# A change to a kernel

A Trainium2 kernel in Tile for eight cores. Each change is traced through the code before it is run; then its result is given, and at the end why.

## The inputs

From the reference program:

~~~python
D_MODEL = 2048
BATCH = 1
SEQ = 512
DEPTH = 1
MIX_WIDTH = D_MODEL
CONV_CH = MIX_WIDTH // 2
CONV_GROUPS = 8
CONV_K = 31
GDN_HEAD_DIM = 128
GDN_V_HEADS = (MIX_WIDTH // 2) // GDN_HEAD_DIM
GDN_QK_HEADS = GDN_V_HEADS // 2
GDN_K_WIDTH = GDN_QK_HEADS * GDN_HEAD_DIM
GDN_V_WIDTH = GDN_V_HEADS * GDN_HEAD_DIM
SHORT_CONV_K = 4
CHUNK = 64
D_FF = ((8 * D_MODEL // 3 + 255) // 256) * 256
FFN_CONV_K = 3
EPS = 1e-6
IN_WIDTH = 2 * CONV_CH + 2 * GDN_K_WIDTH + 2 * GDN_V_WIDTH + 2 * GDN_V_HEADS
kernel_name = "hymba_style_conformer_conv_gated_deltanet_convffn"
_drawn_inputs = setup_float32
def setup_float32(seed: int = 0) -> dict:
    key = jax.random.key(0)
    ks = jax.random.split(key, 24)
    L = DEPTH
    def nrm(k, shape, scale):
        return jax.random.normal(k, shape, jnp.float32) * scale
    dt = jnp.exp(jax.random.uniform(ks[10], (L, GDN_V_HEADS), jnp.float32,
                                    np.log(1e-3).astype(np.float32), np.log(1e-1).astype(np.float32)))
    return {
        "x": nrm(ks[0], (BATCH, SEQ, D_MODEL), 1.0),
        "mix_norm_g": 1.0 + nrm(ks[1], (L, D_MODEL), 0.02),
        "w_in": nrm(ks[2], (L, D_MODEL, IN_WIDTH), D_MODEL ** -0.5),
        "conv_dw_w": nrm(ks[3], (L, CONV_K, CONV_CH), CONV_K ** -0.5),
        "conv_dw_b": nrm(ks[4], (L, CONV_CH), 0.02),
        "conv_ln_g": 1.0 + nrm(ks[5], (L, CONV_CH), 0.02),
        "conv_ln_b": nrm(ks[6], (L, CONV_CH), 0.02),
        "conv_pw_w": nrm(ks[7], (L, CONV_CH, CONV_CH), CONV_CH ** -0.5),
        "conv_pw_b": nrm(ks[8], (L, CONV_CH), 0.02),
        "gdn_conv_w": nrm(ks[9], (L, SHORT_CONV_K, 2 * GDN_K_WIDTH + GDN_V_WIDTH), SHORT_CONV_K ** -0.5),
        "gdn_a_log": jnp.log(jax.random.uniform(ks[11], (L, GDN_V_HEADS), jnp.float32, 1.0, 16.0)),
        "gdn_dt_bias": dt + jnp.log(-jnp.expm1(-dt)),
        "gdn_norm_g": 1.0 + nrm(ks[12], (L, GDN_HEAD_DIM), 0.02),
        "w_out": nrm(ks[13], (L, MIX_WIDTH, D_MODEL), MIX_WIDTH ** -0.5),
        "ffn_norm_g": 1.0 + nrm(ks[14], (L, D_MODEL), 0.02),
        "w_up": nrm(ks[15], (L, D_MODEL, 2 * D_FF), D_MODEL ** -0.5),
        "ffn_conv_w": nrm(ks[16], (L, FFN_CONV_K, D_FF), FFN_CONV_K ** -0.5),
        "ffn_conv_b": nrm(ks[17], (L, D_FF), 0.02),
        "w_down": nrm(ks[18], (L, D_FF, D_MODEL), D_FF ** -0.5),
        "final_norm_g": 1.0 + nrm(ks[19], (D_MODEL,), 0.02),
    }
def setup_float32(seed=0):
    import zlib
    import numpy as np
    out = dict(_drawn_inputs(seed))
    spreads = {}
    factors = {'mix_norm_g': 3.407,
     'conv_dw_b': 19.443,
     'conv_ln_g': 44.416,
     'conv_ln_b': 52.816,
     'conv_pw_b': 35.264,
     'gdn_norm_g': 7.378,
     'ffn_norm_g': 11.71,
     'ffn_conv_b': 16.857,
     'final_norm_g': 8.491}
    for name, (base, spread) in spreads.items():
        noise = np.random.default_rng([zlib.crc32(name.encode()), seed]).standard_normal(out[name].shape)
        drawn = base * np.exp(spread * noise) if base else spread * noise
        out[name] = __import__('jax').numpy.asarray(drawn.astype(out[name].dtype))
    for name, factor in factors.items():
        out[name] = (out[name] * factor).astype(out[name].dtype)
    return out
def setup_inputs():
    return {k: jnp.asarray(v).astype(jnp.bfloat16) for k, v in setup_float32(0).items()}
~~~

## The kernel

This version passes the check below. Parts that the changes do not touch are left out, as marked.

~~~python
from concourse import mybir
import concourse.bass as bass
BF = mybir.dt.bfloat16
F32 = mybir.dt.float32
I32 = mybir.dt.int32
ALU = mybir.AluOpType
ACTF = mybir.ActivationFunctionType
GRP = [list(range(8))]
EPS = 1e-6
AX8 = ("core_a", "core_b", "hbm")
def input_shard_spec():
    return {
        "ffn_norm_g": (None, AX8),
        "conv_dw_w": (None, None, AX8),
        "conv_dw_b": (None, AX8),
        "conv_ln_g": (None, AX8),
        "conv_ln_b": (None, AX8),
        "conv_pw_w": (None, None, AX8),
        "conv_pw_b": (None, AX8),
        "w_out": (None, None, AX8),
        "ffn_conv_w": (None, None, AX8),
        "ffn_conv_b": (None, AX8),
        "w_down": (None, AX8, None),
    }
def kernel(tc, ins, outs):
    nc = tc.nc
    out = outs[0]
    PE, DVE, ACT, POOL, SP = nc.tensor, nc.vector, nc.scalar, nc.gpsimd, nc.sync
    with tc.sbuf_pool(name="keep", bufs=1) as kp, tc.psum_pool(name="ps", bufs=1) as pp:
        mix_cm = tc.sbuf_pool(name="mix", bufs=1)
        mp = mix_cm.__enter__()
        def T(shape, dt=BF, name=None, pool=None, tag=None, bufs=None):
            kw = {}
            if tag is not None:
                kw["tag"] = tag
            if bufs is not None:
                kw["bufs"] = bufs
            return (pool or mp).tile(shape, dt, name=name, **kw)
        def PS(shape, dt=F32, name=None, tag="ps", bufs=4):
            return pp.tile(shape, dt, name=name, tag=tag, bufs=bufs)
        epst = T([128, 1], F32, name="epst", pool=kp)
        DVE.memset(epst[:], EPS)
        def rsqrt(dst, src, scale):
            n = dst.shape[0]
            ACT.activation(dst, src, ACTF.Ln, scale=scale, bias=epst[0:n])
            ACT.activation(dst, dst, ACTF.Exp, scale=-0.5)
        x = T([128, 4, 4, 512], name="x")
        xsrc = ins["x"][0].rearrange("(t p) (c d) -> p t c d", p=128, c=4)
        wkq = T([128, 16, 2, 128], name="wkq", tag="w0")
        win = ins["w_in"][0]
        pid = SP.partition_id()
        hp = pid // 2
        def ld_w(dst, off):
            SP.dma_start(out=dst, in_=win[:, off].rearrange("(k p) c -> p k c", p=128))
        prm1 = T([16, 128], name="prm1")
        ACT.dma_start(out=prm1[:], in_=ins["mix_norm_g"][0].rearrange("(r c) -> r c", c=128))
        for c in range(4):
            SP.dma_start(out=x[:, :, c, :], in_=xsrc[:, :, c, :])
            rows = slice(c * 512, (c + 1) * 512)
            SP.dma_start(out=wkq[:, 4 * c:4 * c + 4, 0, :],
                         in_=win[rows, bass.ds(hp * 128 + 2560, 128)].rearrange("(k p) c -> p k c", p=128))
            SP.dma_start(out=wkq[:, 4 * c:4 * c + 4, 1, :],
                         in_=win[rows, bass.ds(hp * 128 + 2048, 128)].rearrange("(k p) c -> p k c", p=128))
        wba = T([128, 16, 16], name="wba")
        ACT.dma_start(out=wba[:], in_=win[:, 5120:5136].rearrange("(k p) c -> p k c", p=128))
        prm2 = T([96, 128], name="prm2")
        POOL.memset(prm2[:], 0.0)
        pidg = ACT.partition_id()
        hpg = pidg // 2
        ACT.dma_start(out=prm2[0:31, :], in_=ins["conv_dw_w"][0])
        for i, nm in enumerate(["conv_dw_b", "conv_ln_g", "conv_ln_b", "conv_pw_b"]):
            ACT.dma_start(out=prm2[31 + i:32 + i, :], in_=ins[nm][:, :])
        ACT.dma_start(out=prm2[35:36, :], in_=ins["gdn_norm_g"][:, :])
        gw = ins["gdn_conv_w"][0]
        ACT.dma_start(out=prm2[36:40, :], in_=gw[:, bass.ds(hpg * 128, 128)])
        ACT.dma_start(out=prm2[40:44, :], in_=gw[:, bass.ds(hpg * 128 + 512, 128)])
        ACT.dma_start(out=prm2[44:48, :], in_=gw[:, bass.ds(pidg * 128 + 1024, 128)])
        ACT.dma_start(out=prm2[48:50, :], in_=ins["ffn_norm_g"][0].rearrange("(r c) -> r c", c=128))
        for w in range(3):
            ACT.dma_start(out=prm2[50 + 5 * w:55 + 5 * w, :],
                          in_=ins["ffn_conv_w"][0, w, 0:640].rearrange("(r c) -> r c", c=128))
        ACT.dma_start(out=prm2[65:70, :], in_=ins["ffn_conv_b"][0, 0:640].rearrange("(r c) -> r c", c=128))
        ACT.dma_start(out=prm2[70:73, 0:64], in_=ins["ffn_conv_w"][0, :, 640:704])
        ACT.dma_start(out=prm2[73:74, 0:64], in_=ins["ffn_conv_b"][:, 640:704])
        alog = T([128, 2, 8], name="alog")
        ACT.dma_start(out=alog[:, 0, :], in_=ins["gdn_a_log"][:, :].to_broadcast([128, 8]))
        ACT.dma_start(out=alog[:, 1, :], in_=ins["gdn_dt_bias"][:, :].to_broadcast([128, 8]))
        wag = T([128, 16, 2, 128], name="wag", tag="w1")
        ld_w(wag[:, :, 0, :], bass.ds(pid * 128, 128))
        ld_w(wag[:, :, 1, :], bass.ds(pid * 128 + 1024, 128))
        wvz = T([128, 16, 2, 128], name="wvz", tag="w2")
        ld_w(wvz[:, :, 0, :], bass.ds(pid * 128 + 3072, 128))
        ld_w(wvz[:, :, 1, :], bass.ds(pid * 128 + 4096, 128))
        xr = T([128, 4, 256], name="xr")
        SP.dma_start(out=xr[:], in_=ins["x"][0, :, bass.ds(pid * 256, 256)].rearrange("(t p) c -> p t c", p=128))
        wpw = T([128, 8, 128], name="wpw")
        SP.dma_start(out=wpw[:], in_=ins["conv_pw_w"][0].rearrange("(k p) c -> p k c", p=128))
        wo = T([128, 16, 256], name="wo", pool=kp)
        SP.dma_start(out=wo[:], in_=ins["w_out"][0].rearrange("(k p) c -> p k c", p=128))
        wup = T([128, 16, 2, 704], name="wup", pool=kp)
        for k in range(0, 16, 4):
            rows = slice(k * 128, (k + 4) * 128)
            for s in range(2):
                SP.dma_start(out=wup[:, k:k + 4, s, :],
                             in_=ins["w_up"][0, rows, bass.ds(pid * 704 + 5632 * s, 704)].rearrange(
                                 "(k p) c -> p k c", p=128))
        gfin = T([128, 256], name="gfin", pool=kp)
        for q in range(8):
            ACT.dma_start(out=gfin[q * 16:(q + 1) * 16, :],
                          in_=ins["final_norm_g"][q * 256:(q + 1) * 256].unsqueeze(0).to_broadcast([16, 256]))
        ii = T([128, 128], I32, name="ii")
        jj = T([128, 128], I32, name="jj")
        POOL.iota(ii[:], [[1, 128]], base=0, channel_multiplier=0)
        POOL.iota(jj[:], [[0, 128]], base=0, channel_multiplier=1)
        xo = T([128, 128], I32, name="xo")
        DVE.tensor_tensor(xo[:], ii[:], jj[:], ALU.bitwise_xor)
        iif = T([128, 128], F32, name="iif")
        jjf = T([128, 128], F32, name="jjf")
        xof = T([128, 128], F32, name="xof")
        DVE.tensor_copy(iif[:], ii[:])
        DVE.tensor_copy(jjf[:], jj[:])
        DVE.tensor_copy(xof[:], xo[:])
        identb = T([128, 128], name="identb", pool=kp)
        DVE.tensor_tensor(identb[:], iif[:], jjf[:], ALU.is_equal)
        identf = T([128, 128], F32, name="identf", pool=kp)
        DVE.tensor_tensor(identf[:], iif[:], jjf[:], ALU.is_equal)
        onesb = T([128, 128], name="onesb", pool=kp)
        DVE.memset(onesb[:], 1.0)
        onesf = T([128, 128], F32, name="onesf", pool=kp)
        DVE.memset(onesf[:], 1.0)
        uf = T([128, 128], F32, name="uf")
        DVE.tensor_tensor(uf[:], iif[:], jjf[:], ALU.is_ge)
        minc = T([128, 128], name="minc")
        DVE.tensor_tensor(minc[:], iif[:], jjf[:], ALU.is_ge)
        mstr = T([128, 128], name="mstr")
        DVE.tensor_tensor(mstr[:], jjf[:], iif[:], ALU.is_gt)
        yl = T([128, 128], F32, name="yl")
        DVE.tensor_tensor(yl[:], xof[:], mstr[:], ALU.mult)
# ... lines 139 to 144 left out
        cmat = T([128, 128], name="cmat")
        DVE.tensor_scalar(cmat[:], identf[:], -1.0 / 128, None, ALU.add)
        onesm = T([128, 128], name="onesm")
        DVE.memset(onesm[:], 1.0 / 128)
        bsum = T([128, 128], F32, name="bsum", pool=kp)
        xm = T([128, 128], I32, name="xm")
        DVE.tensor_scalar(xm[:], xo[:], 15, None, ALU.bitwise_and)
        xmf = T([128, 128], F32, name="xmf")
        DVE.tensor_copy(xmf[:], xm[:])
        DVE.tensor_scalar(bsum[:], xmf[:], 0.0, None, ALU.is_equal)
        pst = PS([128, 16], BF, name="pst")
        PE.transpose(pst[:], prm1[:], identb[0:16, 0:16])
        gmix = T([128, 16], F32, name="gmix")
        ACT.copy(gmix[:], pst[:])
        pst2 = PS([128, 96], BF, name="pst2")
        PE.transpose(pst2[:], prm2[:], identb[0:96, 0:96])
        prm = T([128, 96], F32, name="prm", pool=kp)
        DVE.tensor_copy(prm[:], pst2[:])
        def col(i):
            return prm[:, i:i + 1]
        dgk = T([128, 8, 128], name="dgk")
        for i in range(8):
            POOL.tensor_scalar(dgk[:, i, :], identb[:], col(36 + i), None, ALU.mult)
        dgw = T([128, 31, 128], name="dgw")
        wh = T([128, 31], F32, name="wh")
        DVE.tensor_scalar(wh[:], prm[:, 0:31], 0.5, None, ALU.mult)
        for i in range(31):
            POOL.tensor_scalar(dgw[:, i, :], identb[:], wh[:, i:i + 1], None, ALU.mult)
        dgv = T([128, 4, 128], name="dgv")
        for i in range(4):
            POOL.tensor_scalar(dgv[:, i, :], identb[:], col(44 + i), None, ALU.mult)
        xg = T([128, 16, 512], name="xg")
        ss = T([128, 4, 4], F32, name="ss")
        psk = PS([128, 512], name="psk", tag="acc", bufs=3)
        psq = PS([128, 512], name="psq", tag="acc", bufs=3)
        for c in range(4):
            for kk in range(4):
                k = 4 * c + kk
                px = PS([128, 4, 128], BF, name=f"px{k}")
                for t in range(4):
                    PE.transpose(px[:, t, :], x[:, t, c, kk * 128:(kk + 1) * 128], identb[:])
                if k % 2 == 0:
                    DVE.tensor_scalar(xg[:, k, :].rearrange("p (t f) -> p t f", t=4), px[:], gmix[:, k:k + 1], None, ALU.mult)
                else:
                    ACT.activation(xg[:, k, :].rearrange("p (t f) -> p t f", t=4), px[:], ACTF.Copy, scale=gmix[:, k:k + 1])
                PE.matmul(psk[:], wkq[:, k, 0, :], xg[:, k, :], start=(k == 0), stop=(k == 15))
                PE.matmul(psq[:], wkq[:, k, 1, :], xg[:, k, :], start=(k == 0), stop=(k == 15))
            for t in range(4):
                if t % 2 == 0:
                    junk = T([128, 512], name=f"junk{c}{t}", tag="junkd", bufs=2)
                    DVE.scalar_tensor_tensor(junk[:], x[:, t, c, :], 1.0, x[:, t, c, :], ALU.mult, ALU.mult,
                                             accum_out=ss[:, t, c:c + 1])
                else:
                    junk = T([128, 512], name=f"junk{c}{t}", tag="junka", bufs=2)
                    ACT.activation(junk[:], x[:, t, c, :], ACTF.Square, accum_out=ss[:, t, c:c + 1])
# ... lines 200 to 202 left out
        rsqrt(rst[:], sst[:], 1.0 / 2048)
        def row_bcast(dst_ps, colsrc):
            for c in range(4):
                dg = T([128, 128], F32, name="dgt", tag="dgt", bufs=4)
                DVE.tensor_scalar(dg[:], identf[:], colsrc(c), None, ALU.mult)
                PE.matmul(dst_ps[:, c * 128:(c + 1) * 128], onesf[:], dg[:], start=True, stop=True)
# ... lines 209 to 256 left out
        ef = T([128, 4, 4], F32, name="ef")
        ACT.activation(ef[:], fac[:], ACTF.Exp)
        eg = T([128, 512], name="eg")
        ACT.activation(eg[:], pgr[:], ACTF.Exp)
        dif = T([128, 512], F32, name="dif", tag="f32", bufs=5)
        for c in range(4):
# ... lines 263 to 265 left out
        dmx = T([128, 512], F32, name="dmx", tag="f32", bufs=5)
        DVE.tensor_scalar(dmx[:], dif[:], 0.0, None, ALU.max)
        dT = T([128, 4, 128], name="dT")
        ACT.activation(dT[:].rearrange("p c f -> p (c f)"), dmn[:], ACTF.Exp)
        dB = T([128, 4, 128], name="dB")
        for c in range(4):
            ACT.activation(dB[:, c, :], dmx[:, c * 128:(c + 1) * 128], ACTF.Exp, scale=-1.0, bias=lnb[:, c:c + 1])
        DVE.tensor_tensor(dT[:], dT[:], minc[:].unsqueeze(1).to_broadcast([128, 4, 128]), ALU.mult)
        def short_conv(psrc, dg, nm):
            buf = T([128, 515], name=f"cb{nm}")
            DVE.memset(buf[:, 0:3], 0.0)
            DVE.tensor_tensor(buf[:, 3:515], psrc[:], rsb[:], ALU.mult)
            pc = PS([128, 512], name=f"pc{nm}")
            for j in range(4):
                PE.matmul(pc[:], dg(j), buf[:, j:j + 512], start=(j == 0), stop=(j == 3))
            s = T([128, 512], name=f"s{nm}")
            ACT.activation(s[:], pc[:], ACTF.Silu)
            return s
        def l2n(s, nm, scale):
            sq = T([128, 512], name=f"sq{nm}", tag="SQ", bufs=2)
            DVE.tensor_tensor(sq[:], s[:], s[:], ALU.mult)
            pn = PS([128, 512], name=f"pn{nm}")
            PE.matmul(pn[:], onesb[:], sq[:], start=True, stop=True)
            r = T([128, 512], F32, name=f"r{nm}", tag="f32", bufs=5)
            rsqrt(r[:], pn[:], 1.0)
            n = T([128, 4, 128], name=f"n{nm}")
            DVE.scalar_tensor_tensor(n[:].rearrange("p c f -> p (c f)"), s[:], scale, r[:], ALU.mult, ALU.mult)
            return n
        ks = short_conv(psk, lambda j: dgk[:, 4 + j, :], "k")
        qs = short_conv(psq, lambda j: dgk[:, j, :], "q")
        kn = l2n(ks, "k", 1.0)
        qn = l2n(qs, "q", 128.0 ** -0.5)
        pkk = PS([128, 4, 128], name="pkk")
        for c in range(4):
            PE.matmul(pkk[:, c, :], kn[:, c, :], kn[:, c, :], start=True, stop=True)
        lb = T([128, 4, 128], name="lb")
        DVE.tensor_tensor(lb[:], pkk[:], dB[:], ALU.mult)
# ... lines 303 to 341 left out
        DVE.tensor_tensor(qg[:].rearrange("p c f -> p (c f)"), qn[:].rearrange("p c f -> p (c f)"), eg[:], ALU.mult)
        pkt = PS([128, 4, 128], BF, name="pkt")
        for c in range(4):
            PE.transpose(pkt[:, c, :], kn[:, c, :], identb[:])
        kbg = T([128, 4, 128], name="kbg")
        kd = T([128, 4, 128], name="kd")
        for c in range(4):
            DVE.tensor_scalar(kbg[:, c, :], pkt[:, c, :], ef[:, 1, c:c + 1], None, ALU.mult)
            ACT.activation(kd[:, c, :], pkt[:, c, :], ACTF.Copy, scale=ef[:, 2, c:c + 1])
        def proj(w, s, nm):
            p = PS([128, 512], name=f"pj{nm}", tag="acc", bufs=3)
            for k in range(16):
                PE.matmul(p[:], w[:, k, s, :], xg[:, k, :], start=(k == 0), stop=(k == 15))
            return p
        pa = proj(wag, 0, "a")
        av = T([128, 512], name="av")
        DVE.tensor_tensor(av[:], pa[:], rsb[:], ALU.mult)
        pg = proj(wag, 1, "g")
        ag = T([128, 512], name="ag")
        DVE.tensor_tensor(ag[:], pg[:], rsb[:], ALU.mult)
        th = T([128, 512], name="th")
        ACT.activation(th[:], ag[:], ACTF.Tanh, scale=0.5)
        ub = T([128, 542], name="ub")
        DVE.memset(ub[:, 0:30], 0.0)
        DVE.scalar_tensor_tensor(ub[:, 30:542], th[:], 1.0, av[:], ALU.add, ALU.mult)
        pu = PS([128, 512], name="pu", tag="acc", bufs=3)
        for j in range(31):
            PE.matmul(pu[:], dgw[:, j, :], ub[:, j:j + 512], start=(j == 0), stop=(j == 30))
        uv = T([128, 512], name="uv")
        ACT.activation(uv[:], pu[:], ACTF.Identity, bias=col(31))
        pcn = PS([128, 512], name="pcn")
        PE.matmul(pcn[:], cmat[:], uv[:], start=True, stop=True)
        sqc = T([128, 512], name="sqc", tag="SQ", bufs=2)
        ACT.activation(sqc[:], pcn[:], ACTF.Square)
        pvr = PS([128, 512], name="pvr")
        PE.matmul(pvr[:], onesm[:], sqc[:], start=True, stop=True)
        rl = T([128, 512], F32, name="rl", tag="f32", bufs=5)
        rsqrt(rl[:], pvr[:], 1.0)
        un = T([128, 512], F32, name="un", tag="f32", bufs=5)
        DVE.tensor_tensor(un[:], pcn[:], rl[:], ALU.mult)
        umine = T([128, 512], name="umine")
        ACT.activation(umine[:], un[:], ACTF.Silu, scale=col(32), bias=col(33))
        uall = T([128, 8, 512], name="uall", tag="w0")
        def gather(dst, src, pat, stream):
            with tc.collective(replica_groups=GRP, shared_outs=[d[:] for d in dst], sems=1, stream=stream) as cc:
                inc = 0
                for d, s, p in zip(dst, src, pat):
                    inc += cc.remote_dma_broadcast_einops(d[:], s[:], remote_sem=cc.sems[0], repeat=p)
                cc.wait_inc(cc.sems[0], inc, acquire=[d[:] for d in dst])
        gather([uall], [umine], ["R p f -> S p R f"], "u")
        pv = proj(wvz, 0, "v")
        vs = short_conv(pv, lambda j: dgv[:, j, :], "v")
        pvt = PS([128, 4, 128], BF, name="pvt")
        for c in range(4):
            PE.transpose(pvt[:, c, :], vs[:, c * 128:(c + 1) * 128], identb[:])
        vb = T([128, 4, 128], name="vb")
        for c in range(4):
            DVE.tensor_scalar(vb[:, c, :], pvt[:, c, :], ef[:, 0, c:c + 1], None, ALU.mult)
        pz = proj(wvz, 1, "z")
        zz = T([128, 512], name="zz")
        DVE.tensor_tensor(zz[:], pz[:], rsb[:], ALU.mult)
        zs = T([128, 512], name="zs")
        ACT.activation(zs[:], zz[:], ACTF.Silu)
        pw_ = PS([128, 4, 128], name="pw_")
        for c in range(4):
            PE.matmul(pw_[:, c, :], tt[:, c, :], kbg[:, c, :], start=True, stop=True)
        wt = T([128, 4, 128], name="wt")
        ACT.copy(wt[:], pw_[:])
        pwT = PS([128, 4, 128], name="pwT")
        for c in range(4):
            PE.matmul(pwT[:, c, :], kbg[:, c, :], tt[:, c, :], start=True, stop=True)
        nwT = T([128, 4, 128], name="nwT")
        DVE.tensor_scalar(nwT[:], pwT[:], -1.0, None, ALU.mult)
        pu2 = PS([128, 4, 128], name="pu2")
        for c in range(4):
            PE.matmul(pu2[:, c, :], tt[:, c, :], vb[:, c, :], start=True, stop=True)
        uu = T([128, 4, 128], name="uu")
        ACT.copy(uu[:], pu2[:])
        pA = PS([128, 3, 128], name="pA")
        for c in range(3):
            PE.matmul(pA[:, c, :], wt[:, c, :], kd[:, c, :], start=True, stop=True)
        aT = T([128, 3, 128], name="aT")
        for c in range(1, 3):
# ... lines 425 to 465 left out
        for h in range(2):
            tk = slice(h * 256, (h + 1) * 256)
            p1 = PS([128, 2, 256], name=f"p1{h}", tag="acc", bufs=3)
            for m in range(2):
                for t in range(2):
                    PE.matmul(p1[:, m, t * 128:(t + 1) * 128], xr[:, 2 * h + t, m * 128:(m + 1) * 128], identb[:],
                              start=(t == 0), stop=False, skip_group_check=True)
                for k in range(8):
                    PE.matmul(p1[:, m, :], wo[:, k, m * 128:(m + 1) * 128], aall[:, k, tk], start=False, stop=False,
                              skip_group_check=True)
                for k in range(8):
                    PE.matmul(p1[:, m, :], wo[:, 8 + k, m * 128:(m + 1) * 128], oall[:, k, tk], start=False,
                              stop=(k == 7), skip_group_check=True)
            p1s.append(p1)
        mix_cm.__exit__(None, None, None)
        late_cm = tc.sbuf_pool(name="late", bufs=1, reuse_waits="tile")
        lp = late_cm.__enter__()
        wdn = T([128, 6, 2048], name="wdn", pool=lp)
        SP.dma_start(out=wdn[:, 0:3, :], in_=ins["w_down"][0, 0:384, :].rearrange("(k p) c -> p k c", p=128))
        SP.dma_start(out=wdn[:, 3:5, :], in_=ins["w_down"][0, 384:640, :].rearrange("(k p) c -> p k c", p=128))
        SP.dma_start(out=wdn[0:64, 5, :], in_=ins["w_down"][0, 640:704, :])
        for h in range(2):
            p1 = p1s[h]
            xgm = T([128, 2, 256], name=f"xgm{h}", pool=lp)
            for m in range(2):
                DVE.tensor_scalar(xgm[:, m, :], p1[:, m, :], col(48 + m), None, ALU.mult)
            sqx = T([128, 2, 256], name=f"sqx{h}", pool=lp)
            ACT.activation(sqx[:], p1[:], ACTF.Square)
            pss = PS([1, 256], name=f"pss{h}")
            for m in range(2):
                PE.matmul(pss[:], onesb[:, 0:1], sqx[:, m, :], start=(m == 0), stop=(m == 1))
            ssm = T([1, 256], F32, name=f"ssm{h}", pool=lp)
            DVE.tensor_copy(ssm[:], pss[:])
            xgh = T([128, 8, 512], name=f"xgh{h}", pool=lp)
            ssh = T([8, 256], F32, name=f"ssh{h}", pool=lp)
            with tc.collective(replica_groups=GRP, shared_outs=[xgh[:], ssh[:]], sems=1, stream=f"x{h}") as cc:
                inc = cc.remote_dma_broadcast_einops(xgh[:], xgm[:].rearrange("p m t -> p (m t)"), remote_sem=cc.sems[0],
                                                     repeat="R p f -> S p R f")
                inc += cc.remote_dma_broadcast_einops(ssh[:], ssm[:], remote_sem=cc.sems[0], repeat="R p t -> S (R p) t")
                cc.wait_inc(cc.sems[0], inc, acquire=[xgh[:], ssh[:]])
            x1g.append(xgh)
            ssr.append(ssh)
            xb = T([128, 2, 256], name=f"xb{h}", pool=lp)
            DVE.tensor_copy(xb[:], p1[:])
            pxt = PS([128, 2, 256], BF, name=f"pxt{h}")
            for t in range(2):
                for m in range(2):
                    PE.transpose(pxt[:, t, m * 128:(m + 1) * 128], xb[:, m, t * 128:(t + 1) * 128], identb[:])
            xrow = T([128, 2, 256], name=f"xrow{h}", pool=lp)
            ACT.copy(xrow[:], pxt[:])
            xrs = T([128, 2, 256], name=f"xrs{h}", pool=lp)
            with tc.collective(replica_groups=GRP, shared_outs=[xrs[:]], sems=1, stream=f"r{h}") as cc:
                inc = cc.remote_dma_broadcast_einops(xrs[:], xrow[:], remote_sem=cc.sems[0],
                                                     rearrange="R (S j) t f -> S (R j) t f")
                cc.wait_inc(cc.sems[0], inc, acquire=[xrs[:]])
            xres.append(xrs)
        act = T([128, 6, 512], name="act", pool=lp)
        gus = [T([128, 2, 514], name=f"gu{m}", pool=lp) for m in range(6)]
        for m in range(6):
            DVE.memset(gus[m][:, 0, 0:2], 0.0)
        rs2 = []
        for h in range(2):
            pr2 = PS([128, 256], name=f"pr2{h}")
            PE.matmul(pr2[:], onesf[0:8, :], ssr[h][:], start=True, stop=True)
            r2 = T([128, 256], F32, name=f"r2{h}", pool=lp)
            rsqrt(r2[:], pr2[:], 1.0 / 2048)
            rs2.append(r2)
        def up(h, m):
            M = 128 if m < 5 else 64
            pgu = PS([128, 2, 256], name=f"pgu{h}{m}", tag="acc", bufs=3)
            for s in range(2):
                for k in range(16):
                    PE.matmul(pgu[0:M, s, :], wup[:, k, s, m * 128:m * 128 + M], x1g[h][:, k // 2, (k % 2) * 256:(k % 2 + 1) * 256],
                              start=(k == 0), stop=(k == 15), skip_group_check=True)
            gu = gus[m]
            o = h * 256
            DVE.tensor_tensor(gu[0:M, :, 2 + o:258 + o], pgu[0:M], rs2[h][0:M].unsqueeze(1).to_broadcast([M, 2, 256]), ALU.mult)
            if m < 5:
                ws = [prm[0:M, 50 + 5 * w + m:51 + 5 * w + m] for w in range(3)]
                bb = prm[0:M, 65 + m:66 + m]
            else:
                ws = [prm[0:M, 70 + w:71 + w] for w in range(3)]
                bb = prm[0:M, 73:74]
            c1 = T([128, 256], name=f"c1{h}{m}", pool=lp, tag="c1", bufs=2)
            c2 = T([128, 256], name=f"c2{h}{m}", pool=lp, tag="c2", bufs=2)
            DVE.tensor_scalar(c1[0:M], gu[0:M, 0, o:o + 256], ws[0], bb, ALU.mult, ALU.add)
            DVE.scalar_tensor_tensor(c2[0:M], gu[0:M, 0, o + 1:o + 257], ws[1], c1[0:M], ALU.mult, ALU.add)
            c3 = T([128, 256], name=f"c3{h}{m}", pool=lp, tag="c3", bufs=2)
            DVE.scalar_tensor_tensor(c3[0:M], gu[0:M, 0, o + 2:o + 258], ws[2], c2[0:M], ALU.mult, ALU.add)
            sl = T([128, 256], name=f"sl{h}{m}", pool=lp, tag="sl", bufs=2)
            ACT.activation(sl[0:M], c3[0:M], ACTF.Silu)
            DVE.tensor_tensor(act[0:M, m, o:o + 256], sl[0:M], gu[0:M, 1, 2 + o:258 + o], ALU.mult)
        def down(t):
            part = T([128, 2048], name=f"part{t}", pool=lp, tag="part", bufs=2)
            for cc4 in range(4):
                cs = slice(cc4 * 512, (cc4 + 1) * 512)
                pd = PS([128, 512], name=f"pd{t}{cc4}", tag="acc", bufs=3)
                for k in range(6):
                    M = 128 if k < 5 else 64
                    PE.matmul(pd[:], act[0:M, k, t * 128:(t + 1) * 128], wdn[0:M, k, cs], start=(k == 0), stop=(k == 5))
                if cc4 % 2 == 0:
                    ACT.copy(part[:, cs], pd[:])
                else:
                    DVE.tensor_copy(part[:, cs], pd[:])
            red = T([128, 256], name=f"red{t}", pool=lp)
            with tc.collective(replica_groups=GRP, shared_outs=[red[:]], shared_ins=[part[:]], sems=1, stream=f"s{t}") as cc:
                inc = cc.remote_dma_broadcast_einops(red[:], part[:], remote_sem=cc.sems[0],
                                                     reduce="R (S j) (q f) -> S (q j) f", sizes=dict(q=8), op=ALU.add)
                cc.wait_inc(cc.sems[0], inc, acquire=[red[:]], acquire_for_writing=[part[:]])
            return red
        def final(t, red):
            y = T([128, 256], F32, name=f"y{t}", pool=lp, tag="y", bufs=2)
            DVE.tensor_tensor(y[:], red[:], xres[t // 2][:, t % 2, :], ALU.add)
            jk = T([128, 256], name=f"jk{t}", pool=lp, tag="jk", bufs=2)
            sy = T([128, 1], F32, name=f"sy{t}", pool=lp, tag="sy", bufs=2)
# ... lines 581 to 608 left out
~~~

## The check

Each version is built for the chip and then run in the instruction-level simulator with its race detector on. The run must end, and the outputs must be finite and agree with the reference within bounds. A version can fail by a data race, a semaphore race, a deadlock, NaN or inf, wrong values, a read of memory that it has not written, or a refusal by the build. The simulator fills memory that was never written with NaN and refuses most reads of bytes that still belong to an earlier tile. Tile gives a tile its slot at its first write; tiles of one tag take their slots in the order in which the code first writes them, while other ready work may be reordered; a deadlock over slots is found when the kernel is built.

## Change 1, to the kernel above

~~~diff
--- before.py
+++ after.py
@@ -38,6 +38,7 @@
             return (pool or mp).tile(shape, dt, name=name, **kw)
         def PS(shape, dt=F32, name=None, tag="ps", bufs=4):
             return pp.tile(shape, dt, name=name, tag=tag, bufs=bufs)
+        ACT.preload_act_table_set("natural_log_exp_and_others")
         epst = T([128, 1], F32, name="epst", pool=kp)
         DVE.memset(epst[:], EPS)
         def rsqrt(dst, src, scale):
@@ -53,7 +54,7 @@
         def ld_w(dst, off):
             SP.dma_start(out=dst, in_=win[:, off].rearrange("(k p) c -> p k c", p=128))
         prm1 = T([16, 128], name="prm1")
-        ACT.dma_start(out=prm1[:], in_=ins["mix_norm_g"][0].rearrange("(r c) -> r c", c=128))
+        POOL.dma_start(out=prm1[:], in_=ins["mix_norm_g"][0].rearrange("(r c) -> r c", c=128))
         for c in range(4):
             SP.dma_start(out=x[:, :, c, :], in_=xsrc[:, :, c, :])
             rows = slice(c * 512, (c + 1) * 512)
@@ -62,29 +63,22 @@
             SP.dma_start(out=wkq[:, 4 * c:4 * c + 4, 1, :],
                          in_=win[rows, bass.ds(hp * 128 + 2048, 128)].rearrange("(k p) c -> p k c", p=128))
         wba = T([128, 16, 16], name="wba")
-        ACT.dma_start(out=wba[:], in_=win[:, 5120:5136].rearrange("(k p) c -> p k c", p=128))
-        prm2 = T([96, 128], name="prm2")
-        POOL.memset(prm2[:], 0.0)
-        pidg = ACT.partition_id()
+        SP.dma_start(out=wba[:], in_=win[:, 5120:5136].rearrange("(k p) c -> p k c", p=128))
+        prm2 = T([48, 128], name="prm2")
+        pidg = POOL.partition_id()
         hpg = pidg // 2
-        ACT.dma_start(out=prm2[0:31, :], in_=ins["conv_dw_w"][0])
+        gw = ins["gdn_conv_w"][0]
+        POOL.dma_start(out=prm2[40:44, :], in_=gw[:, bass.ds(hpg * 128 + 512, 128)])
+        POOL.dma_start(out=prm2[36:40, :], in_=gw[:, bass.ds(hpg * 128, 128)])
+        POOL.dma_start(out=prm2[0:31, :], in_=ins["conv_dw_w"][0])
+        POOL.dma_start(out=prm2[44:48, :], in_=gw[:, bass.ds(pidg * 128 + 1024, 128)])
         for i, nm in enumerate(["conv_dw_b", "conv_ln_g", "conv_ln_b", "conv_pw_b"]):
-            ACT.dma_start(out=prm2[31 + i:32 + i, :], in_=ins[nm][:, :])
-        ACT.dma_start(out=prm2[35:36, :], in_=ins["gdn_norm_g"][:, :])
-        gw = ins["gdn_conv_w"][0]
-        ACT.dma_start(out=prm2[36:40, :], in_=gw[:, bass.ds(hpg * 128, 128)])
-        ACT.dma_start(out=prm2[40:44, :], in_=gw[:, bass.ds(hpg * 128 + 512, 128)])
-        ACT.dma_start(out=prm2[44:48, :], in_=gw[:, bass.ds(pidg * 128 + 1024, 128)])
-        ACT.dma_start(out=prm2[48:50, :], in_=ins["ffn_norm_g"][0].rearrange("(r c) -> r c", c=128))
-        for w in range(3):
-            ACT.dma_start(out=prm2[50 + 5 * w:55 + 5 * w, :],
-                          in_=ins["ffn_conv_w"][0, w, 0:640].rearrange("(r c) -> r c", c=128))
-        ACT.dma_start(out=prm2[65:70, :], in_=ins["ffn_conv_b"][0, 0:640].rearrange("(r c) -> r c", c=128))
-        ACT.dma_start(out=prm2[70:73, 0:64], in_=ins["ffn_conv_w"][0, :, 640:704])
-        ACT.dma_start(out=prm2[73:74, 0:64], in_=ins["ffn_conv_b"][:, 640:704])
+            POOL.dma_start(out=prm2[31 + i:32 + i, :], in_=ins[nm][:, :])
+        POOL.dma_start(out=prm2[35:36, :], in_=ins["gdn_norm_g"][:, :])
         alog = T([128, 2, 8], name="alog")
-        ACT.dma_start(out=alog[:, 0, :], in_=ins["gdn_a_log"][:, :].to_broadcast([128, 8]))
-        ACT.dma_start(out=alog[:, 1, :], in_=ins["gdn_dt_bias"][:, :].to_broadcast([128, 8]))
+        POOL.dma_start(out=alog[:, 0, :], in_=ins["gdn_a_log"][:, :].to_broadcast([128, 8]))
+        POOL.dma_start(out=alog[:, 1, :], in_=ins["gdn_dt_bias"][:, :].to_broadcast([128, 8]))
+        prm3 = T([26, 128], name="prm3")
         wag = T([128, 16, 2, 128], name="wag", tag="w1")
         ld_w(wag[:, :, 0, :], bass.ds(pid * 128, 128))
         ld_w(wag[:, :, 1, :], bass.ds(pid * 128 + 1024, 128))
@@ -104,10 +98,16 @@
                 SP.dma_start(out=wup[:, k:k + 4, s, :],
                              in_=ins["w_up"][0, rows, bass.ds(pid * 704 + 5632 * s, 704)].rearrange(
                                  "(k p) c -> p k c", p=128))
-        gfin = T([128, 256], name="gfin", pool=kp)
-        for q in range(8):
-            ACT.dma_start(out=gfin[q * 16:(q + 1) * 16, :],
-                          in_=ins["final_norm_g"][q * 256:(q + 1) * 256].unsqueeze(0).to_broadcast([16, 256]))
+        POOL.memset(prm3[:], 0.0)
+        SP.dma_start(out=prm3[0:2, :], in_=ins["ffn_norm_g"][0].rearrange("(r c) -> r c", c=128))
+        for w in range(3):
+            SP.dma_start(out=prm3[2 + 5 * w:7 + 5 * w, :],
+                         in_=ins["ffn_conv_w"][0, w, 0:640].rearrange("(r c) -> r c", c=128))
+        SP.dma_start(out=prm3[17:22, :], in_=ins["ffn_conv_b"][0, 0:640].rearrange("(r c) -> r c", c=128))
+        SP.dma_start(out=prm3[22:25, 0:64], in_=ins["ffn_conv_w"][0, :, 640:704])
+        SP.dma_start(out=prm3[25:26, 0:64], in_=ins["ffn_conv_b"][:, 640:704])
+        g8 = T([8, 256], name="g8")
+        SP.dma_start(out=g8[:], in_=ins["final_norm_g"][:].rearrange("(q f) -> q f", q=8))
         ii = T([128, 128], I32, name="ii")
         jj = T([128, 128], I32, name="jj")
         POOL.iota(ii[:], [[1, 128]], base=0, channel_multiplier=0)
@@ -152,27 +152,29 @@
         xmf = T([128, 128], F32, name="xmf")
         DVE.tensor_copy(xmf[:], xm[:])
         DVE.tensor_scalar(bsum[:], xmf[:], 0.0, None, ALU.is_equal)
+        selq = T([128, 128], name="selq")
+        DVE.tensor_scalar(xm[:], ii[:], 4, None, ALU.logical_shift_right)
+        DVE.tensor_copy(xmf[:], xm[:])
+        DVE.tensor_tensor(selq[:], xmf[:], jjf[:], ALU.is_equal)
         pst = PS([128, 16], BF, name="pst")
         PE.transpose(pst[:], prm1[:], identb[0:16, 0:16])
         gmix = T([128, 16], F32, name="gmix")
         ACT.copy(gmix[:], pst[:])
-        pst2 = PS([128, 96], BF, name="pst2")
-        PE.transpose(pst2[:], prm2[:], identb[0:96, 0:96])
-        prm = T([128, 96], F32, name="prm", pool=kp)
+        pst2 = PS([128, 48], BF, name="pst2")
+        PE.transpose(pst2[:], prm2[:], identb[0:48, 0:48])
+        prm = T([128, 48], F32, name="prm", pool=kp)
         DVE.tensor_copy(prm[:], pst2[:])
         def col(i):
             return prm[:, i:i + 1]
         dgk = T([128, 8, 128], name="dgk")
-        for i in range(8):
-            POOL.tensor_scalar(dgk[:, i, :], identb[:], col(36 + i), None, ALU.mult)
+        for i in (4, 5, 6, 7, 0, 1, 2, 3):
+            DVE.tensor_scalar(dgk[:, i, :], identb[:], col(36 + i), None, ALU.mult)
         dgw = T([128, 31, 128], name="dgw")
-        wh = T([128, 31], F32, name="wh")
-        DVE.tensor_scalar(wh[:], prm[:, 0:31], 0.5, None, ALU.mult)
         for i in range(31):
-            POOL.tensor_scalar(dgw[:, i, :], identb[:], wh[:, i:i + 1], None, ALU.mult)
+            (POOL if i % 4 == 3 else DVE).tensor_scalar(dgw[:, i, :], identb[:], col(i), None, ALU.mult)
         dgv = T([128, 4, 128], name="dgv")
         for i in range(4):
-            POOL.tensor_scalar(dgv[:, i, :], identb[:], col(44 + i), None, ALU.mult)
+            DVE.tensor_scalar(dgv[:, i, :], identb[:], col(44 + i), None, ALU.mult)
         xg = T([128, 16, 512], name="xg")
         ss = T([128, 4, 4], F32, name="ss")
         psk = PS([128, 512], name="psk", tag="acc", bufs=3)
@@ -271,6 +273,13 @@
         for c in range(4):
             ACT.activation(dB[:, c, :], dmx[:, c * 128:(c + 1) * 128], ACTF.Exp, scale=-1.0, bias=lnb[:, c:c + 1])
         DVE.tensor_tensor(dT[:], dT[:], minc[:].unsqueeze(1).to_broadcast([128, 4, 128]), ALU.mult)
+        def sigm(src, nm, scale=1.0, bias=0.0):
+            e = T([128, 512], F32, name=f"e{nm}", tag="f32", bufs=5)
+            ACT.activation(e[:], src, ACTF.Exp, scale=-1.0)
+            ACT.activation(e[:], e[:], ACTF.Ln, bias=1.0)
+            g = T([128, 512], name=f"g{nm}", tag="SG", bufs=3)
+            ACT.activation(g[:], e[:], ACTF.Exp, scale=-1.0)
+            return g
         def short_conv(psrc, dg, nm):
             buf = T([128, 515], name=f"cb{nm}")
             DVE.memset(buf[:, 0:3], 0.0)
@@ -279,7 +288,7 @@
             for j in range(4):
                 PE.matmul(pc[:], dg(j), buf[:, j:j + 512], start=(j == 0), stop=(j == 3))
             s = T([128, 512], name=f"s{nm}")
-            ACT.activation(s[:], pc[:], ACTF.Silu)
+            DVE.tensor_tensor(s[:], pc[:], sigm(pc[:], nm)[:], ALU.mult)
             return s
         def l2n(s, nm, scale):
             sq = T([128, 512], name=f"sq{nm}", tag="SQ", bufs=2)
@@ -359,11 +368,10 @@
         pg = proj(wag, 1, "g")
         ag = T([128, 512], name="ag")
         DVE.tensor_tensor(ag[:], pg[:], rsb[:], ALU.mult)
-        th = T([128, 512], name="th")
-        ACT.activation(th[:], ag[:], ACTF.Tanh, scale=0.5)
+        th = sigm(ag[:], "a")
         ub = T([128, 542], name="ub")
         DVE.memset(ub[:, 0:30], 0.0)
-        DVE.scalar_tensor_tensor(ub[:, 30:542], th[:], 1.0, av[:], ALU.add, ALU.mult)
+        DVE.tensor_tensor(ub[:, 30:542], th[:], av[:], ALU.mult)
         pu = PS([128, 512], name="pu", tag="acc", bufs=3)
         for j in range(31):
             PE.matmul(pu[:], dgw[:, j, :], ub[:, j:j + 512], start=(j == 0), stop=(j == 30))
@@ -379,8 +387,9 @@
         rsqrt(rl[:], pvr[:], 1.0)
         un = T([128, 512], F32, name="un", tag="f32", bufs=5)
         DVE.tensor_tensor(un[:], pcn[:], rl[:], ALU.mult)
+        DVE.tensor_scalar(un[:], un[:], col(32), col(33), ALU.mult, ALU.add)
         umine = T([128, 512], name="umine")
-        ACT.activation(umine[:], un[:], ACTF.Silu, scale=col(32), bias=col(33))
+        DVE.tensor_tensor(umine[:], un[:], sigm(un[:], "u")[:], ALU.mult)
         uall = T([128, 8, 512], name="uall", tag="w0")
         def gather(dst, src, pat, stream):
             with tc.collective(replica_groups=GRP, shared_outs=[d[:] for d in dst], sems=1, stream=stream) as cc:
@@ -401,7 +410,15 @@
         zz = T([128, 512], name="zz")
         DVE.tensor_tensor(zz[:], pz[:], rsb[:], ALU.mult)
         zs = T([128, 512], name="zs")
-        ACT.activation(zs[:], zz[:], ACTF.Silu)
+        DVE.tensor_tensor(zs[:], zz[:], sigm(zz[:], "z")[:], ALU.mult)
+        pst3 = PS([128, 26], BF, name="pst3")
+        PE.transpose(pst3[:], prm3[:], identb[0:26, 0:26])
+        prf = T([128, 26], F32, name="prf", pool=kp)
+        DVE.tensor_copy(prf[:], pst3[:])
+        pgf = PS([128, 256], name="pgf")
+        PE.matmul(pgf[:], selq[0:8, :], g8[:], start=True, stop=True)
+        gfin = T([128, 256], name="gfin", pool=kp)
+        ACT.copy(gfin[:], pgf[:])
         pw_ = PS([128, 4, 128], name="pw_")
         for c in range(4):
             PE.matmul(pw_[:, c, :], tt[:, c, :], kbg[:, c, :], start=True, stop=True)
@@ -480,15 +497,11 @@
         mix_cm.__exit__(None, None, None)
         late_cm = tc.sbuf_pool(name="late", bufs=1, reuse_waits="tile")
         lp = late_cm.__enter__()
-        wdn = T([128, 6, 2048], name="wdn", pool=lp)
-        SP.dma_start(out=wdn[:, 0:3, :], in_=ins["w_down"][0, 0:384, :].rearrange("(k p) c -> p k c", p=128))
-        SP.dma_start(out=wdn[:, 3:5, :], in_=ins["w_down"][0, 384:640, :].rearrange("(k p) c -> p k c", p=128))
-        SP.dma_start(out=wdn[0:64, 5, :], in_=ins["w_down"][0, 640:704, :])
         for h in range(2):
             p1 = p1s[h]
             xgm = T([128, 2, 256], name=f"xgm{h}", pool=lp)
             for m in range(2):
-                DVE.tensor_scalar(xgm[:, m, :], p1[:, m, :], col(48 + m), None, ALU.mult)
+                DVE.tensor_scalar(xgm[:, m, :], p1[:, m, :], prf[:, m:m + 1], None, ALU.mult)
             sqx = T([128, 2, 256], name=f"sqx{h}", pool=lp)
             ACT.activation(sqx[:], p1[:], ACTF.Square)
             pss = PS([1, 256], name=f"pss{h}")
@@ -512,13 +525,20 @@
                 for m in range(2):
                     PE.transpose(pxt[:, t, m * 128:(m + 1) * 128], xb[:, m, t * 128:(t + 1) * 128], identb[:])
             xrow = T([128, 2, 256], name=f"xrow{h}", pool=lp)
-            ACT.copy(xrow[:], pxt[:])
+            gate = ACT.copy(xrow[:], pxt[:])
             xrs = T([128, 2, 256], name=f"xrs{h}", pool=lp)
             with tc.collective(replica_groups=GRP, shared_outs=[xrs[:]], sems=1, stream=f"r{h}") as cc:
                 inc = cc.remote_dma_broadcast_einops(xrs[:], xrow[:], remote_sem=cc.sems[0],
                                                      rearrange="R (S j) t f -> S (R j) t f")
                 cc.wait_inc(cc.sems[0], inc, acquire=[xrs[:]])
             xres.append(xrs)
+        wdn = T([128, 6, 2048], name="wdn", pool=lp)
+        for ks_, src in (((slice(0, 128), slice(0, 3)), ins["w_down"][0, 0:384, :].rearrange("(k p) c -> p k c", p=128)),
+                         ((slice(0, 128), slice(3, 5)), ins["w_down"][0, 384:640, :].rearrange("(k p) c -> p k c", p=128)),
+                         ((slice(0, 64), 5), ins["w_down"][0, 640:704, :])):
+            wd = SP.dma_start(out=wdn[ks_[0], ks_[1], :], in_=src)
+            tc.add_manual_dep(wd.ins, gate.ins.name, mybir.DependencyInfo(mybir.DependencyClass.Sync, mybir.DependencyReason.DATA),
+                              reason="keep the queues free for the exchanges")
         act = T([128, 6, 512], name="act", pool=lp)
         gus = [T([128, 2, 514], name=f"gu{m}", pool=lp) for m in range(6)]
         for m in range(6):
@@ -541,20 +561,25 @@
             o = h * 256
             DVE.tensor_tensor(gu[0:M, :, 2 + o:258 + o], pgu[0:M], rs2[h][0:M].unsqueeze(1).to_broadcast([M, 2, 256]), ALU.mult)
             if m < 5:
-                ws = [prm[0:M, 50 + 5 * w + m:51 + 5 * w + m] for w in range(3)]
-                bb = prm[0:M, 65 + m:66 + m]
+                ws = [prf[0:M, 2 + 5 * w + m:3 + 5 * w + m] for w in range(3)]
+                bb = prf[0:M, 17 + m:18 + m]
             else:
-                ws = [prm[0:M, 70 + w:71 + w] for w in range(3)]
-                bb = prm[0:M, 73:74]
+                ws = [prf[0:M, 22 + w:23 + w] for w in range(3)]
+                bb = prf[0:M, 25:26]
             c1 = T([128, 256], name=f"c1{h}{m}", pool=lp, tag="c1", bufs=2)
             c2 = T([128, 256], name=f"c2{h}{m}", pool=lp, tag="c2", bufs=2)
             DVE.tensor_scalar(c1[0:M], gu[0:M, 0, o:o + 256], ws[0], bb, ALU.mult, ALU.add)
             DVE.scalar_tensor_tensor(c2[0:M], gu[0:M, 0, o + 1:o + 257], ws[1], c1[0:M], ALU.mult, ALU.add)
             c3 = T([128, 256], name=f"c3{h}{m}", pool=lp, tag="c3", bufs=2)
             DVE.scalar_tensor_tensor(c3[0:M], gu[0:M, 0, o + 2:o + 258], ws[2], c2[0:M], ALU.mult, ALU.add)
+            e = T([128, 256], F32, name=f"fe{h}{m}", pool=lp, tag="fe", bufs=2)
+            ACT.activation(e[0:M], c3[0:M], ACTF.Exp, scale=-1.0)
+            ACT.activation(e[0:M], e[0:M], ACTF.Ln, bias=1.0)
             sl = T([128, 256], name=f"sl{h}{m}", pool=lp, tag="sl", bufs=2)
-            ACT.activation(sl[0:M], c3[0:M], ACTF.Silu)
-            DVE.tensor_tensor(act[0:M, m, o:o + 256], sl[0:M], gu[0:M, 1, 2 + o:258 + o], ALU.mult)
+            ACT.activation(sl[0:M], e[0:M], ACTF.Exp, scale=-1.0)
+            c4 = T([128, 256], name=f"c4{h}{m}", pool=lp, tag="c4", bufs=2)
+            DVE.tensor_tensor(c4[0:M], c3[0:M], gu[0:M, 1, 2 + o:258 + o], ALU.mult)
+            DVE.tensor_tensor(act[0:M, m, o:o + 256], sl[0:M], c4[0:M], ALU.mult)
         def down(t):
             part = T([128, 2048], name=f"part{t}", pool=lp, tag="part", bufs=2)
             for cc4 in range(4):
~~~

### Trace

1. Hunks in order.
 - `ACT.preload_act_table_set("natural_log_exp_and_others")` is added.
 - prm1, prm2 and alog loads move to POOL; wba moves to SP. prm2 shrinks from 96 to 48 rows and loses its memset.
 - prm3 [26,128] and g8 [8,256] are new; the eight gfin DMAs go.
 - selq is built, reusing xm and xmf. prm is 48 columns wide.
 - dgk and dgv move to DVE, dgw is split between POOL and DVE, and `wh` goes.
 - `sigm` (tags "f32" and "SG") replaces Silu and Tanh in short_conv, the GLU gate, umine and zs.
 - prf, pgf and gfin are made after zs.
 - wdn's loads move after the exchanges, with a manual dependency on `gate`.
 - The FFN Silu becomes Exp, Ln, Exp with tags "fe" and "c4".

2. prm2 without a memset: is each row written? The DMAs cover 0:31, then 31, 32, 33, 34 (the four-name loop), 35, 36:40, 40:44 and 44:48. That is 48 of 48 rows, each 128 columns wide. `PE.transpose(pst2[:], prm2[:], identb[0:48, 0:48])` therefore reads written bytes only.

3. prm3: `POOL.memset(prm3[:], 0.0)` precedes the DMAs in the code, and Tile tracks the write-after-write. Rows are 0:2, then 2:7, 7:12, 12:17, then 17:22, 22:25 and 25:26. The half rows 22 to 25 hold zeros beyond column 64. Readers: `prf[:, m:m+1]` takes 0 and 1; taps at `2+5*w+m` run from 2 to 16; the bias is at 17 to 21; for m=5 the taps are 22 to 24 and the bias 25. These match old columns 48 to 73 shifted by 48. The two transposes write 48 and 26 bf16 columns from the tile start, even counts, so the Trainium skill's warning about odd 2-byte transpose counts is not met.

4. gfin: selq[j,i] is 1 where i>>4 equals j. xm is overwritten after xmf took its old value, and xmf after bsum read it, all in code order that Tile tracks. `PE.matmul(pgf[:], selq[0:8, :], g8[:])` has K=8, M=128, N=256, 1 KiB of one bank, and gives row i the g8 row i//16, the same as the old q*16 blocks. Both operands are bf16 at partition 0. ACT copies it to SBUF. The values are equal to the old ones.

5. GLU scale: formerly ub was (tanh(ag/2)+1)*av with dgw halved. Now ub is sigmoid(ag)*av and dgw uses `col(i)` unhalved. The product is the same. `wh` has no printed reader left. dgw's POOL operands are identb, prm and dgw, all SBUF, so GpSimd never meets PSUM.

6. Does "f32" with 5 slots, or "SG" with 3, jam? The first writes after dmx go ek, eq, rk, rq, ea, rl, un, eu, ev, ez over the printed lines. At eu, only un must stay live; rl dies at un's write. Each SG tile is read by one following product. No printed tile holds a slot while waiting for a later one. In short_conv, pc is read by ACT and then by DVE, and the second read needs ACT's result, so no same-bank overlap arises. The DVE product has one PSUM input, s and sigm being SBUF. Lines 303 to 341 are left out and nothing is assumed of them.

7. wdn: the three loads write partitions 0:128 of k 0:3 and 3:5, and 0:64 of k=5. `down` reads `wdn[0:M, k, cs]` with M=64 at k=5, so all read bytes are written. The dependency names `wd.ins` and the last `gate`, h=1's copy of pxt. That copy needs p1, xb and the transposes, none of which reads wdn; no cycle appears. The gate copy is ordered before wdn by intent; the exchange itself is not waited for, and does not need to be.

8. The new FFN path in range: xgm carries ffn_norm_g near 11.7, so gu is about 11.7 per unit, w_up being scaled by D_MODEL^-0.5. Three taps with scale 3^-0.5 keep c3 near sigma 11.7; over about 2.9 million values the extreme is some 5.2 sigma, about -61, plus a bias of spread 0.34. exp(61) is about 3e26, inside fp32, whose limit is exp(88.7). Finite, with moderate margin. `fe` and `c4` add 2 and 1 KiB, small growth.

9. The same question for the mixer gates: k, q, v, z and ag come from x normalised and scaled by mix_norm_g near 3.4, then unit-scale weights. Extremes are near 18 before the short conv and of similar size after it. exp(18) is harmless.

10. Now umine. `uv` is centred by cmat and divided by its group deviation over 128 channels, so `pcn*rl` is close to unit variance. Then `DVE.tensor_scalar(un[:], un[:], col(32), col(33), ALU.mult, ALU.add)` multiplies by conv_ln_g, which is (1 + 0.02n)*44.416, and adds conv_ln_b, spread about 0.02*52.816 = 1.06. So un has sigma near 44. `sigm` then does `ACT.activation(e[:], src, ACTF.Exp, scale=-1.0)`, that is exp(-un) into fp32. It overflows where un < -88.7, that is, below about -2.0 standard deviations. A near-Gaussian value does so about 2 percent of the time: of 128*512 = 65,536 elements on one core, some 1,500. At -3 deviations exp(133) is about 1e57, against an fp32 top of 3.4e38. The result is +inf.

11. Does a later line remove it? Ln of inf+1 presumably stays +inf; the Trainium skill states for Exp that an input of -Inf gives 0, so g would be 0 and un*0 = 0, close to the true silu. The final product may thus be right. But the infinity has already been written to tile `e`, and the old line, `ACTF.Silu` with scale and bias inside one instruction, never wrote such a value. No clamp stands between un and Exp. The old exponentials printed for dT and dB went through min and max with 0, which bound them.

12. Remaining: `ACTF.Ln, bias=1.0` takes a float where rsqrt uses a tile `epst`; the Trainium skill allows an immediate bias, while the builder's treatment of it does not show in the printed lines. The preload call is likewise a builder matter. POOL's `pidg` feeds only POOL DMAs on printed lines.

13. Weighing: no race, slot jam or unwritten read was found. The overflow in umine's Exp depends on data alone, so it is met on every schedule, early, before the u gather. The forecast is an infinity on the way, counted by the check as such. The residual doubt is whether an infinity that a later Exp turns to zero is tolerated.

Verdict before the run: it produces NaN or inf (chance of passing: 20 in 100).

### Result

The version produced NaN or inf.

~~~text
concourse.bass_interp.WorkerFailure: Worker process crashed during simulation: 1 (exit code 1), 2 (exit code 1), 3 (exit code 1), 4 (exit code 1), 5 (exit code 1), 6 (exit code 1), 7 (exit code 1), 8 (exit code 1)
Worker 1 raised bass_rust.NonfiniteError: dt.float32@un_932_set:[[512, 128], [1, 512]]_acted has 1626 nonfinite elements, 2.4810791015625%
(The other workers' errors are in this exception's `raised`, and on stderr.)
~~~

## Trying a fix

Step 10: `un` feeds Exp with scale=-1.0; 1626 of 65,536 results, 2.48 percent, are nonfinite on worker 1. Clamping below before Exp suffices. Step 8's 5.2 sigma ignores `ffn_conv_w`'s spread: a channel with tap norm 2.5 gives `c3` sigma 29, so -88.7 is reachable; clamp there too.

~~~diff
--- before.py
+++ after.py
@@ -389,4 +389,5 @@
         DVE.tensor_tensor(un[:], pcn[:], rl[:], ALU.mult)
         DVE.tensor_scalar(un[:], un[:], col(32), col(33), ALU.mult, ALU.add)
+        DVE.tensor_scalar(un[:], un[:], -30.0, None, ALU.max)
         umine = T([128, 512], name="umine")
         DVE.tensor_tensor(umine[:], un[:], sigm(un[:], "u")[:], ALU.mult)
@@ -574,4 +575,5 @@
             DVE.scalar_tensor_tensor(c3[0:M], gu[0:M, 0, o + 2:o + 258], ws[2], c2[0:M], ALU.mult, ALU.add)
             e = T([128, 256], F32, name=f"fe{h}{m}", pool=lp, tag="fe", bufs=2)
+            DVE.tensor_scalar(c3[0:M], c3[0:M], -30.0, None, ALU.max)
             ACT.activation(e[0:M], c3[0:M], ACTF.Exp, scale=-1.0)
             ACT.activation(e[0:M], e[0:M], ACTF.Ln, bias=1.0)
~~~

Both exponentials are now at most exp(30), about 1e13. Below -30 the product of value and sigmoid is about -3e-12 instead of nearly zero, negligible even after the gate. The clamps are in place, take no tile and no PSUM, and Tile orders them before the Exp. The mixer's other gates stay well under 88. What remains is anything the early stop hid: the delayed `wdn` loads, the exchanges, or the accuracy of the Exp and Ln chain. Chance of passing: 82 in 100.

The patched version passed the check.

The run confirms that with both clamps no non-finite value is reported and the outputs agree with the reference; the patched version was not run on a chip. The patch cures the overflow at its source and keeps the Exp, Ln, Exp gates, giving up only exact values below -30, at about 3e-12 before the FFN's gate product. No run had the `un` clamp without the `c3` clamp, so the need for the `c3` clamp is not proven.

## Why change 1 failed

The simulator raises NonfiniteError on a non-finite activation result, whatever later lines make of it; the rule comes from the message. Before the change, `ACTF.Silu` took the affine and the gate in one instruction, so no exponential was written out.

Nothing printed shows harm on a chip, since a +inf, if carried through Ln, would give a gate of 0. The Trainium skill's page on ScalarE gives Exp of -Inf as 0; that Ln keeps +Inf is assumed here and was not run on a chip.

The trace in hindsight. The forecast was right, by the true cause, and step 10 decided it. One number is off there: "exp(133) is about 1e57" should be about 6e57. Step 6's "No printed tile holds a slot while waiting for a later one" is false for `un`: it keeps its "f32" slot until the product for `umine`, which needs the later tile `eu` of the same tag. With five slots this does no harm. Step 11's claim that the old exponentials "went through min and max with 0" rests partly on left-out lines: the line that makes `dmx` with `ALU.max` is printed; the line that makes `dmn` is not. The results settle step 12's doubts about the build, since simulation began with the preload and `bias=1.0` in place, and step 13's doubt: an infinity on the way is not tolerated. Whether step 8's range fails in a run is not shown, since the failing run stopped earlier and the patched version clamps `c3`. Its -61 is too small all the same: by estimate the widest of the 5632 channels has a sigma near 30, so -61 is about two deviations there and -88.7 about three, and the "moderate margin" does not hold. Step 9's "of similar size" after the short conv makes the same slip, harmlessly, since those values stay far from 88.

To carry over. When a fused Silu or a Tanh gate is rewritten as Exp, Ln, Exp, work out the most negative input from the actual gains of the inputs and their spread over the channels, and check, for the Exp's own result to be finite, that exp of its magnitude stays below the fp32 limit or that a clamp such as the patch's at -30 precedes it.
